# Hybrid trunk: convolution, dense FFN, latent attention and mixture of experts

A Trainium2 kernel in Tile, and a series of changes to it. Each change is traced through the code, then its result is given.

The residual `xT` stays in SBUF while `Stream` brings the weights in chunks, most of them sixteen 128×128 blocks, and splits each into a high and a low part; TensorE sums the products of these parts in PSUM. After a convolution layer with a dense FFN, latent attention runs as four `Pair` objects of two heads each, and a mixture of experts follows, with gathers and accumulating stores by indirect DMA. In the attention part, under `tc.manual_schedule()`, each `emit` is one slot: it calls its items, which mostly issue TensorE work, and then runs the stages that earlier items returned, such as ScalarE and VectorE evacuations. `q_sb`, `k_sb` and `krh` have one buffer each in `mp`, so a pair's first write to one of them waits until the pair before has finished with it. Tile places the semaphores; the slot numbers in `plan` and `lay` set the issue order.

## The inputs

The reference program's inputs, by name, type and shape:

~~~text
x: float32 [1, 512, 1024]
positions: int32 [1, 512]
norm_mix: float32 [2, 1024]
norm_ffn: float32 [2, 1024]
conv_w_in: float32 [1, 1024, 3072]
conv_w: float32 [1, 3, 1024]
conv_w_out: float32 [1, 1024, 1024]
mla_w_down: float32 [1, 1024, 704]
mla_q_a_norm: float32 [1, 384]
mla_kv_a_norm: float32 [1, 256]
mla_w_uq: float32 [1, 384, 1536]
mla_w_ukv: float32 [1, 256, 2048]
mla_q_norm: float32 [1, 192]
mla_k_norm: float32 [1, 192]
mla_w_o: float32 [1, 1024, 1024]
ffn_w_gate: float32 [1, 1024, 2816]
ffn_w_up: float32 [1, 1024, 2816]
ffn_w_down: float32 [1, 2816, 1024]
moe_router: float32 [1, 1024, 8]
moe_w_gate: float32 [1, 8, 1024, 2048]
moe_w_up: float32 [1, 8, 1024, 2048]
moe_w_down: float32 [1, 8, 2048, 1024]
~~~

## The kernel

This version passes the check below. Parts that the changes do not touch are left out, as marked.

~~~python
import math
from contextlib import ExitStack
from functools import partial
from itertools import chain
import concourse.bass as bass
import concourse.tile as tile
from concourse import mybir
from concourse.bass import ds
from concourse._compat import with_exitstack
F32 = mybir.dt.float32
F32R = mybir.dt.float32r
BF16 = mybir.dt.bfloat16
I32 = mybir.dt.int32
AF = mybir.ActivationFunctionType
ALU = mybir.AluOpType
AX = mybir.AxisListType
PSUM = bass.MemoryType.PSUM
DRAM = bass.MemoryType.DRAM
P = 128
T = 512
D = 1024
NB = D // P
TB = T // P
EPS = 1e-6
H = 8
NE = 8
CAPS = (152, 152, 144, 140, 132, 128, 124, 116)
RANKS = (0, 1, 2, 3, 4, 5, 6)
NS = 1
CAP = max(CAPS)
HC = CAP // 2
ROWS = 4 * CAP
NO = NE - NS
NF = 16
CW = 2176
TW = 16
LOADS = 7
PAIRS = ((0, 1), (2, 3), (4, 5), (6,), (7,))
V_MIX0, V_FFN0, V_MIX1, V_FFN1 = 0, 8, 16, 24
V_CONV = 32
V_QA = 56
V_KVA = 59
V_QN = 61
V_KN = 62
NV = 63
class Stream:
# ... lines 47 to 53 left out
    def grow(self, pool, n):
        self.ring = [(pool, n)] * n + self.ring
    def load(self, parts=None):
# ... lines 57 to 59 left out
        t = pool.tile([P, wt], F32, name="w_raw", tag="w_raw", bufs=n)
# ... lines 61 to 70 left out
    def split_hi(self):
        k = self.n_split
        _, w, lo_dt, wt = self.chunks[k]
        hi = self.pool.tile([P, wt], F32R, name="w_hi", tag="w_hi", bufs=self.ahead + 1)
# ... lines 75 to 77 left out
    def split_lo(self):
        k = self.n_lo
        _, w, lo_dt, wt = self.chunks[k]
        lo = self.pool.tile([P, wt], lo_dt, name="w_lo", tag="w_lo", bufs=self.ahead + 1)
# ... lines 82 to 84 left out
    def split(self, parts=None, lag=False):
# ... lines 86 to 92 left out
        hi = self.hi[k] = self.pool.tile([P, wt], F32R, name="w_hi", tag="w_hi", bufs=self.ahead + 1)
        lo = self.lo[k] = self.pool.tile([P, wt], lo_dt, name="w_lo", tag="w_lo", bufs=self.ahead + 1)
# ... lines 95 to 107 left out
    def chunk(self):
# ... lines 109 to 117 left out
        return self.hi[self.k], self.lo[self.k]
    def block(self):
        if self.j == TW:
            self.chunk()
            self.j = 0
        s = slice(self.j * P, (self.j + 1) * P)
        self.j += 1
        return self.hi[self.k][:, s], self.lo[self.k][:, s]
class Blocks:
    def __init__(self, tiles):
        self.tiles = tiles
    def __getitem__(self, idx):
        return self.tiles[idx[1] // 4][idx[0], idx[1] % 4, idx[2]]
@with_exitstack
def hybrid_trunk_kernel(ctx, tc, xT_in, pos_in, vecs_in, rope_g, invf_in, ident_in, cst_in, info_in, dslot_in,
# ... lines 133 to 139 left out
    cpool = ctx.enter_context(tc.tile_pool(name="cpool", bufs=1))
    spool = ctx.enter_context(tc.tile_pool(name="spool", bufs=2))
    dram = ctx.enter_context(tc.tile_pool(name="dram", bufs=1, space=DRAM))
# ... lines 143 to 151 left out
    def right(c, name):
        return c.enter_context(tc.tile_pool(name=name, bufs=1, side="right"))
    xtctx = ExitStack()
    xT = right(xtctx, "xtpool").tile([P, NB, T], F32, name="xT")
# ... lines 156 to 159 left out
    vec = cpool.tile([P, NV], F32, name="vec")
# ... lines 161 to 170 left out
    ident = cpool.tile([P, P], F32, name="ident")
    ones = cpool.tile([P, P], F32, name="ones")
    nc.vector.memset(ones, 1.0)
    mhalf = cpool.tile([P, 16], F32, name="mhalf")
    nc.vector.memset(mhalf, -0.5)
    ones_b = cpool.tile([P, P], BF16, name="ones_b")
    nc.vector.memset(ones_b, 1.0)
    ident_b = cpool.tile([P, P], BF16, name="ident_b")
    tri = cpool.tile([P, P], BF16, name="tri")
    mask_b = cpool.tile([P, P], BF16, name="mask_b")
    info = cpool.tile([P, TB, 3 + 3 * NE], BF16, name="info")
    rest = cpool.tile([P, 76 + NE + NO + CAP], F32, name="rest")
    dslot = cpool.tile([P, 2], F32, name="dslot")
    rhl = cpool.tile([P, NB, 2 * NE], F32R, name="rhl")
    def constants(pool):
        nc.sync.dma_start(ident, ident_in)
        tri_f = pool.tile([P, P], F32, name="trif", bufs=1)
        nc.sync.dma_start(tri_f, cst_in[:, 0:P])
        mask_f = pool.tile([P, P], F32, name="maskf", bufs=1)
        nc.sync.dma_start(mask_f, cst_in[:, P:2 * P])
        rt = pool.tile([P, NB, NE], F32, name="rt", bufs=1)
        nc.sync.dma_start(rt, router_in)
        inf = pool.tile([P, TB, 3], F32, name="inf", bufs=1)
# ... lines 194 to 203 left out
        zero = pool.tile([P, T], F32, name="zero", tag="t1")
# ... lines 205 to 216 left out
    def col(i):
        return vec[:, i:i + 1]
    def rows3(pss, n, xh, xl, xb=None):
        at = [(ps, kc) for ps in pss for kc in range(n)]
        while at:
            m = min(len(at), TW - ws.j % TW)
            part, at = at[:m], at[m:]
            w = [ws.block() for _ in part]
            if xb is None:
                for (ps, kc), (wh, wl) in zip(part, w):
                    mm(ps, wh, xh[:, kc, :], start=kc == 0, stop=False)
                    mm(ps, wh, xl[:, kc, :], start=False, stop=False)
                    mm(ps, wl, xh[:, kc, :], start=False, stop=kc == n - 1)
                continue
            for (ps, kc), (wh, _) in zip(part, w):
                mm(ps, wh, xh[:, kc, :], start=kc == 0, stop=False)
                mm(ps, wh, xl[:, kc, :], start=False, stop=False)
            for (ps, kc), (_, wl) in zip(part, w):
                mm(ps, wl, xb[:, kc, :], start=False, stop=kc == n - 1)
# ... lines 236 to 242 left out
    def quarter(part, i, dt=F32R):
        return xpool.tile([P, 4, T], dt, name=f"x{part}{i}", tag=f"x{part}{i}")
    def arena(part):
        return Blocks([quarter(part, i) for i in range(2)])
    def new_xs():
        return arena("h"), arena("l"), xpool.tile([P, T], F32, name="acc")
    def sumsq(acc, kb, src, pool):
        if kb == 0:
            act(acc, src, AF.Square)
        else:
            sq = pool.tile([P, T], F32, name="sq", tag="sq")
            act(sq, src, AF.Square)
            tt(acc, acc, sq, ALU.add)
    def split_x(xs, kb, g, pool, xb=None):
        xh, xl, acc = xs
        act(xh[:, kb, :], xT[:, kb, :], AF.Copy, scale=col(g + kb))
# ... lines 259 to 262 left out
    def tok_sums(ps, acc):
        for tb in range(TB):
            mm(ps[:, tb:tb + 1], acc[:, tb * P:(tb + 1) * P], ones[:, 0:1], start=True, stop=True)
    rctx = ExitStack()
    rope_pool = rctx.enter_context(tc.tile_pool(name="rope", bufs=1))
    with tc.tile_pool(name="dn", bufs=1) as dn, tc.tile_pool(name="dt", bufs=2) as dt, \
            tc.tile_pool(name="dps", bufs=8, space=PSUM) as dps:
        def psum():
            return dps.tile([P, T], F32, name="ps", tag="ps")
        def norm_bcast(acc):
            ps = psum()
            mm(ps, ones, acc, start=True, stop=True)
            m = dt.tile([P, T], F32, name="t1")
            ts(m, ps, 1.0 / D, EPS, op0=ALU.mult, op1=ALU.add)
            r = dt.tile([P, T], F32, name="rb")
            rsqrt(r, m, dt.tile([P, T], F32, name="t2"))
# ... lines 279 to 281 left out
        warm = dt.tile([P, T], BF16, name="warm", bufs=1)
# ... lines 283 to 287 left out
        xb = dn.tile([P, NB, T], BF16, name="xb")
# ... lines 289 to 305 left out
        gh = dn.tile([P, 11, T], F32R, name="ah")
        gl = dn.tile([P, 11, T], F32R, name="al")
        gb = dn.tile([P, 11, T], BF16, name="ab")
        vpad = [dn.tile([P, T + 2], F32, name=f"vp{i}") for i in range(2)]
        for t in vpad:
            nc.vector.memset(t[:, 0:2], 0.0)
        for i in range(NB):
# ... lines 313 to 315 left out
            if i == 0:
                r = norm_bcast(xs[2])
                r2 = dn.tile([P, T], F32, name="r2")
                tt(r2, r, r, ALU.mult)
            c = dt.tile([P, T], F32, name="t1")
# ... lines 321 to 323 left out
            y = dt.tile([P, T], F32, name="t2")
# ... lines 325 to 327 left out
            b = dt.tile([P, T], F32, name="t1")
# ... lines 329 to 337 left out
        xb = dn.tile([P, NB, T], BF16, name="xb")
# ... lines 339 to 344 left out
        for half in range(2):
            ah = dn.tile([P, 11, T], F32R, name="ah")
            al = dn.tile([P, 11, T], F32R, name="al")
            ab = dn.tile([P, 11, T], BF16, name="ab")
            for f in range(11):
# ... lines 350 to 353 left out
                g = dt.tile([P, T], F32, name="t1")
                tt(g, pg, r, ALU.mult)
                act(g, g, AF.Silu)
                u = dt.tile([P, T], F32, name="t2")
# ... lines 358 to 364 left out
            for fos in PAIRS:
                rows = [psum() for _ in fos]
                rows3(rows, 11, ah, al, ab)
                for fo, ps in zip(fos, rows):
                    tt(xT[:, fo, :], ps, xT[:, fo, :], ALU.add)
                    if half == 1:
                        split_x(xs, fo, V_MIX1, dt)
    man = ExitStack()
    man.enter_context(tc.manual_schedule())
# ... lines 374 to 376 left out
    mp = mctx.enter_context(tc.tile_pool(name="mp", bufs=1))
    mps = mctx.enter_context(tc.tile_pool(name="mps", bufs=8, space=PSUM))
    mt = mctx.enter_context(tc.tile_pool(name="mt", bufs=2))
    m1ctx = ExitStack()
    m1 = m1ctx.enter_context(tc.tile_pool(name="m1", bufs=1))
    def psum():
        return mps.tile([P, T], F32, name="ps", tag="ps")
    def small(shape, name, bufs=2):
        return spool.tile([P] + shape, F32, name=name, tag=f"s_{name}", bufs=bufs)
    def bc(ap, shape):
        return ap[:, :, None].to_broadcast(shape)
    def split_ps(hi, lo, ps, g=None):
        if g is None:
            return [lambda: nc.scalar.copy(hi, ps), lambda: tt(lo, ps, hi.bitcast(F32), ALU.subtract)]
        return [lambda: act(hi, ps, AF.Copy, scale=g),
                lambda: stt(lo, ps, g, hi.bitcast(F32), op0=ALU.mult, op1=ALU.subtract)]
    def split_next(n=4):
        k = ws.n_split
        w = ws.chunks[k][1]
        ws.hi[k], ws.lo[k] = [ws.pool.tile([P, CW], dt, name=t, tag=t, bufs=2)
                              for t, dt in (("w_hi", F32R), ("w_lo", ws.chunks[k][2]))]
        ws.n_split += 1
        ws.n_lo += 1
        def step(i):
            c = slice(i * w // n, (i + 1) * w // n)
            hi, raw = ws.hi[k][:, c], ws.raw[k][:, c]
            nc.scalar.copy(hi, raw)
            def low():
                tt(ws.lo[k][:, c], raw, hi.bitcast(F32), ALU.subtract)
                if i == n - 1:
                    del ws.raw[k]
                    if ws.n_raw < ws.raw_limit:
                        list(ws.load())
            return [low]
        return [partial(step, i) for i in range(n)]
    slot, due = [0], []
    def emit(*items):
        now = []
        for f in items:
            for n, stage in enumerate(f() or ()):
                now.append((slot[0] + 1 + n, stage))
        ready = [x for x in due if x[0] <= slot[0]]
        due[:] = [x for x in due if x[0] > slot[0]] + now
        for _, stage in sorted(ready, key=lambda x: x[0]):
            stage()
        slot[0] += 1
    ch = mp.tile([P, 5, T], F32R, name="ch")
    cl = mp.tile([P, 5, T], F32R, name="cl")
    acc_q = m1.tile([P, T], F32, name="acc_q")
    m = cpool.tile([P, 12], F32, name="m12")
    rs = cpool.tile([P, 12], F32, name="rs12")
    r1sq = cpool.tile([P, 4], F32, name="r1sq")
    ssr = cpool.tile([P, 4], F32, name="ssr")
    sc2 = cpool.tile([P, 8], F32, name="sc2")
    r1, s_cq, s_ckv = rs[:, 0:4], rs[:, 4:8], rs[:, 8:12]
    def down_mm():
        ps = psum()
        rows3([ps], NB, xs[0], xs[1])
        return ps
    def first_two():
        pss = [psum() for _ in range(2)]
        w = [[ws.block() for _ in range(NB)] for _ in pss]
        for kcs in (range(NB - 1), (NB - 1,)):
            for ps, blocks in zip(pss, w):
                for kc in kcs:
                    wh, wl = blocks[kc]
                    mm(ps, wh, xs[0][:, kc, :], start=kc == 0, stop=False)
                    mm(ps, wh, xs[1][:, kc, :], start=False, stop=False)
                    mm(ps, wl, xs[0][:, kc, :], start=False, stop=kc == NB - 1)
        return kr_row(pss[0]) + down(0, pss[1])
    def down(i, ps=None):
        ps = ps or down_mm()
        acc = acc_q if i < 3 else acc_kv
        sq = acc if i in (0, 3) else mt.tile([P, T], F32, name="sq", tag="p", bufs=4)
        g = V_QA + i
        def high():
            act(ch[:, i, :], ps, AF.Copy, scale=col(g))
            act(sq, ps, AF.Square)
        def low():
            stt(cl[:, i, :], ps, col(g), ch[:, i, :].bitcast(F32), op0=ALU.mult, op1=ALU.subtract)
            if sq is not acc:
                tt(acc, acc, sq, ALU.add)
        return [high, low]
    def token_scale(c, acc, n):
        ps = psum()
        tok_sums(ps[:, 0:4], acc)
        mc = m[:, c:c + 4]
# ... lines 464 to 473 left out
    def rope(dst, src, nh, which, t0=0, nt=TB, tt=tt):
        t = [tables[:, which, i, t0:t0 + nt, None, :].to_broadcast([P, nt, nh, 32]) for i in range(4)]
        a = mt.tile([P, 4, 32], F32, name="ra", bufs=1).rearrange("p (t h) d -> p t h d", h=nh)
        b = mt.tile([P, 4, 32], F32, name="rb2", bufs=1).rearrange("p (t h) d -> p t h d", h=nh)
# ... lines 478 to 485 left out
    class Pair:
        def __init__(s, hp):
            s.hp = hp
            s.n_h, s.n_o = (0, 1, 2, 4)[hp], (3, 5, 6, 7)[hp]
            s.qT, s.kT, s.qr, s.kr, s.p = {}, {}, {}, {}, {}
        def begin(s):
            s.q_sb = mp.tile([P, TB, 2, 192], F32, name="q_sb")
            s.k_sb = mp.tile([P, TB, 2, P], F32, name="k_sb")
            s.v = [mt.tile([P, TB, 2, P], F32R, name=n) for n in ("vh", "vl")]
            s.ssq, s.ssk = small([TB, 2], "ssq"), small([TB, 2], "ssk")
        def arenas(s):
            s.o = [t[:, 2 * (s.hp % 2):2 * (s.hp % 2) + 2, :] for t in o_ar]
            s.qr = [t[:, 0, :] for t in qk_ar]
            s.kr = [[t[:, 1, :], t[:, 2, :]] for t in qk_ar]
            s.qTl = [t[:, 3, :] for t in qk_ar]
        def kv(s, tb):
            wh, wl = ws.hi[NA + s.n_h], ws.lo[NA + s.n_h]
            t_s = slice(tb * P, (tb + 1) * P)
            ps = psum()
            for kc in range(2):
                w_s = slice(1152 + kc * 512, 1152 + (kc + 1) * 512)
                mm(ps, ch[:, 3 + kc, t_s], wh[:, w_s], start=kc == 0, stop=False)
                mm(ps, ch[:, 3 + kc, t_s], wl[:, w_s], start=False, stop=False)
                mm(ps, cl[:, 3 + kc, t_s], wh[:, w_s], start=False, stop=kc == 1)
            pv = ps.rearrange("p (h k d) -> p h k d", h=2, k=2)
            hi, lo = split_ps(s.v[0][:, tb], s.v[1][:, tb], pv[:, :, 1, :], s_ckv[:, tb:tb + 1])
            def high():
                nc.scalar.copy(s.k_sb[:, tb], pv[:, :, 0, :])
                for h in range(2):
                    junk = mt.tile([P, 192], F32, name="junk", bufs=1)
# ... lines 516 to 518 left out
        def q(s, tb):
# ... lines 520 to 527 left out
            def copy():
                nc.scalar.copy(s.q_sb[:, tb], ps.rearrange("p (h d) -> p h d", h=2))
                for h in range(2):
                    junk = mt.tile([P, 192], F32, name="junk", bufs=1)
                    act(junk, ps[:, h * 192:(h + 1) * 192], AF.Square, accum_out=s.ssq[:, tb, h:h + 1])
            return [copy]
        def k_scales(s):
# ... lines 535 to 543 left out
            s.krh = mp.tile([P, TB, 2, 2, 64], F32, name="krh")
            for h in range(2):
                nc.gpsimd.tensor_tensor(s.krh[:, :, h], kr.to_broadcast([P, TB, 2, 64]),
                                        s_k[:, :, h:h + 1, None].to_broadcast([P, TB, 2, 64]), ALU.mult)
        def k_scaled(s):
            for h in range(2):
                tt(s.k_sb[:, :, h, :], s.k_sb[:, :, h, :], s.a_k[:, :, h:h + 1].to_broadcast([P, TB, P]), ALU.mult)
        def q_rope(s, i):
            if i == 0:
                s.qro = mp.tile([P, TB, 2, 64], F32, name="qro")
            t_s = slice(2 * i, 2 * i + 2)
            rope(s.qro[:, t_s], s.q_sb[:, t_s, :, 128:192], 2, 0, 2 * i, 2, nc.gpsimd.tensor_tensor if s.hp else tt)
        def q_scales(s):
            s_q = small([TB, 2], "s_q")
            ssq = s.ssq
# ... lines 559 to 563 left out
        def transposed(s, dst, src, g=None):
            ps = psum()
            for tb in range(TB):
                nc.tensor.transpose(ps[:, tb * P:(tb + 1) * P], src(tb), ident)
            return split_ps(dst[0], dst[1], ps, g)
        def tr_kr(s, h):
            return s.transposed(s.kr[h], lambda tb: s.krh[:, tb, h].rearrange("p u d -> p (u d)"))
# ... lines 571 to 575 left out
            def high():
                for h in range(2):
                    nc.scalar.copy(s.qr[h][own[h], :], ps[own[h], :])
            def low():
                for h in range(2):
                    tt(s.qr[h][own[1 - h], :], ps[own[h], :], s.qr[h][own[h], :].bitcast(F32), ALU.subtract)
            return [high, low]
        def tr_k(s, h):
            s.kT[h] = [mt.tile([P, T], F32R, name=n) for n in ("kTh", "kTl")]
            return s.transposed(s.kT[h], lambda tb: s.k_sb[:, tb, h, :], col(V_KN))
        def tr_q(s, h):
            s.qT[h] = [mt.tile([P, T], F32R, name="qTh"), s.qTl[h]]
            return s.transposed(s.qT[h], lambda tb: s.q_sb[:, tb, h, 0:P], col(V_QN))
        def scores(s, h, qb):
            n = (qb + 1) * P
            q_s = slice(qb * P, n)
            ps = psum()
            i = 0
            for a, b in ((0, 0), (0, 1), (1, 0)):
                mm(ps[:, 0:n], s.qT[h][a][:, q_s], s.kT[h][b][:, 0:n], start=i == 0, stop=False)
                i += 1
            for k in s.kr[h]:
                mm(ps[:, 0:n], s.qr[h][:, q_s], k[:, 0:n], start=False, stop=False)
            mm(ps[:, q_s], ident_b, mask_b, start=False, stop=True)
            sc = ps[:, 0:n]
            mx, rsum = small([1], "mx", 4), small([1], "rsum", 4)
            sq_ap = s.s_q[:, qb, h:h + 1]
            p = s.p[h, qb] = mt.tile([P, T], F32, name="p", bufs=4)[:, 0:n]
            def high():
                nc.vector.tensor_reduce(mx, sc, axis=AX.X, op=ALU.max)
                ts(mx, mx, sq_ap, -1.0, op0=ALU.mult, op1=ALU.mult)
            def exp():
                act(p, sc, AF.Exp, bias=mx, scale=sq_ap, accum_out=rsum)
            def scale():
                nc.vector.reciprocal(rsum, rsum)
                ts(p, p, rsum, None, op0=ALU.mult)
            return [high, exp, scale]
        def probs(s, h, qb):
            p = s.p.pop((h, qb))
            if qb == 0:
                s.pt = [mp.tile([P, TB, T], F32R, name=n) for n in ("pth", "ptl")]
            n = (qb + 1) * P
            q_s = slice(qb * P, n)
            pt = psum()
            for kb in range(qb + 1):
                nc.tensor.transpose(pt[:, kb * P:(kb + 1) * P], p[:, kb * P:(kb + 1) * P], ident)
            hi, lo = [t[:, 0:qb + 1, q_s] for t in s.pt]
            return split_ps(hi, lo, pt[:, 0:n].rearrange("p (k q) -> p k q", q=P))
        def values(s, h):
            ps = psum()
            vh, vl = s.v
            for kb in range(TB):
# ... lines 628 to 632 left out
        def out_mm(s, ps, fo):
            wh, wl = ws.hi[NA + s.n_o], ws.lo[NA + s.n_o]
            for h in range(2):
                b_s = slice((2 * fo + h) * P, (2 * fo + h + 1) * P)
                mm(ps, wh[:, b_s], s.o[0][:, h, :], start=h == 0, stop=False)
                mm(ps, wh[:, b_s], s.o[1][:, h, :], start=False, stop=False)
                mm(ps, wl[:, b_s], s.o[0][:, h, :], start=False, stop=h == 1)
        def out_row(s, fo):
            ps = psum()
            s.out_mm(ps, fo)
            return [lambda: tt(xT[:, fo, :], ps, xT[:, fo, :], ALU.add)]
    pairs = [Pair(hp) for hp in range(4)]
    p0, p1 = pairs[0:2]
    def tr(p, *names):
        return [partial(getattr(p, "tr_" + n[:-1]), int(n[-1])) if n[-1].isdigit() else getattr(p, "tr_" + n)
                for n in names]
    def kr_row(ps):
        return [lambda: nc.scalar.copy(kr_raw, ps)]
    def kr_transposed():
        pst = psum()
        for tb in range(TB):
            nc.tensor.transpose(pst[:, tb * 64:(tb + 1) * 64], kr_raw[0:64, tb * P:(tb + 1) * P], ident[0:64, 0:64])
        def copy():
            nc.vector.tensor_copy(kr_t, pst[:, 0:256].rearrange("p (t d) -> p t d", t=TB))
        def rest():
            rope(kr, kr_t[:, :, None, :], 1, 1)
            for tb in range(TB):
                junk = mt.tile([P, 192], F32, name="junk", bufs=1)
                act(junk[:, 0:64], kr_t[:, tb, :], AF.Square, accum_out=ssr[:, tb:tb + 1])
            tt(ssr, ssr, r1sq, ALU.mult)
        return [copy, rest]
    def kv_scale():
        token_scale(8, acc_kv, 256)
        tt(sc2[:, 4:8], s_ckv, s_ckv, ALU.mult)
    def q_scale():
        token_scale(4, acc_q, 384)
        tt(sc2[:, 0:4], s_cq, s_cq, ALU.mult)
    kr_raw = mt.tile([P, T], F32, name="kr_raw", tag="p", bufs=4)
    kr_t = m1.tile([P, TB, 64], F32, name="kr_t")
    kr = mp.tile([P, TB, 1, 64], F32, name="kr")
    kv, q = [[[partial(g, tb) for tb in range(TB)] for g in gs] for gs in ([p.kv for p in pairs], [p.q for p in pairs])]
    emit(*split_next())
    emit(first_two)
    emit(partial(token_scale, 0, xs[2], D))
    acc_kv = xpool.tile([P, T], F32, name="acc")
    emit(partial(down, 1))
    emit(kr_transposed)
    emit(*split_next())
    emit(partial(down, 2))
    emit(*split_next())
    p0.begin()
    emit(partial(down, 3))
    emit(partial(down, 4), q_scale)
    w = split_next()
    emit(q[0][0], w[0])
    emit(q[0][1], w[1])
    emit(q[0][2], w[2], kv_scale)
    emit(q[0][3], w[3], partial(p0.q_rope, 0))
# ... lines 691 to 694 left out
    emit(kv[0][0])
    emit(kv[0][1], partial(p0.q_rope, 1))
    emit(kv[0][2], *tr(p0, "q0"))
    emit(kv[0][3], *tr(p0, "q1"))
    p1.begin()
    emit(*tr(p0, "qr"), q[1][0])
    emit(q[1][1], p0.k_scales)
    emit(q[1][2], p0.q_scales)
    emit(q[1][3], p0.k_scaled)
    emit(*tr(p0, "k0"), kv[1][0])
    emit(*tr(p0, "k1", "kr0"))
    emit(kv[1][1])
    emit(kv[1][2])
    m1ctx.close()
    lay = [dict(n=15, S=(0, 1, 2, 3, 7, 8, 9, 10), T=(4, 5, 6, 7, 11, 12, 13, 14), V=11, W=(6, 9, 11, 13)),
           *[dict(n=28, S=(0, 3, 6, 9, 14, 17, 20, 23), T=(4, 7, 10, 13, 18, 21, 24, 27), V=16,
                  W=(4, 6, 7, 8, 17, 21, 22, 24))] * 2,
           dict(n=16, S=(0, 1, 2, 3, 8, 9, 10, 11), T=(4, 5, 6, 7, 12, 13, 14, 15), V=11, W=(3, 5, 7, 9))]
    def later(f, *args):
        return lambda: [partial(f, *args)]
    def plan(hp):
        cur, nxt, prv, y = pairs[hp], pairs[hp + 1] if hp < 3 else None, pairs[hp - 1] if hp else None, lay[hp]
        f = [[] for _ in range(y["n"])]
        def put(i, *fs):
            f[i].extend(fs)
        if prv:
            put(2, partial(prv.values, 1))
            put(0 if nxt else 3, *tr(cur, "k1", "q1"))
            put(1 if nxt else 4, *tr(cur, "kr1"))
        put(y["V"], partial(cur.values, 0))
        for i, (n_s, n_t) in enumerate(zip(y["S"], y["T"])):
            put(n_t, partial(cur.probs, *divmod(i, TB)))
            f[n_s].insert(0 if nxt and hp else len(f[n_s]), partial(cur.scores, *divmod(i, TB)))
        o = [partial(prv.out_row, fo) for fo in range(NB)] if prv else None
        if hp == 0:
            put(0, later(nxt.q_rope, 0))
            put(1, kv[1][3], later(nxt.q_rope, 1))
            put(3, *tr(cur, "kr1"))
            put(4, later(nxt.k_scales))
            put(5, later(nxt.k_scaled))
            put(7, *tr(nxt, "k0"))
            put(9, *tr(nxt, "kr0"), later(nxt.q_scales))
            put(11, *tr(nxt, "q0"))
            put(12, *tr(nxt, "qr"))
        elif nxt:
            put(1, nxt.begin, kv[hp + 1][0])
            put(3, kv[hp + 1][1])
            put(4, kv[hp + 1][2])
            put(5, kv[hp + 1][3])
            put(6, later(nxt.k_scales))
            put(7, q[hp + 1][0])
            put(8, q[hp + 1][1])
            put(10, q[hp + 1][2])
            put(10, later(nxt.k_scaled))
            put(11, q[hp + 1][3])
            put(9, later(nxt.q_rope, 0))
            put(12, later(nxt.q_rope, 1))
            put(13, *tr(nxt, "k0"))
            put(14, *tr(nxt, "kr0"))
            put(17, *tr(nxt, "q0"))
            put(21, later(nxt.q_scales))
            put(23, *tr(nxt, "qr"))
            for i, fo in zip((12, 15, 18, 19, 21, 22, 25, 26), o):
                put(i, fo)
        else:
            for i, fo in zip((5, 6, 7, 9, 13, 14), o):
                put(i, fo)
        return f
    todo = []
    for hp in range(4):
        for i, fs in enumerate(plan(hp)):
            if i in lay[hp]["W"]:
                todo = todo or split_next()
                fs = fs + [todo.pop(0)]
            emit(*fs)
    emit(partial(pairs[2].out_row, 6))
    emit(partial(pairs[2].out_row, 7))
    emit()
    emit(partial(pairs[3].values, 1))
    while due:
        emit()
    acc = xpool.tile([P, T], F32, name="acc")
    mctx.close()
    rctx.close()
    mraw = ctx.enter_context(tc.tile_pool(name="mraw", bufs=1, reuse_waits="tile"))
    wmoe = ctx.enter_context(tc.tile_pool(name="wmoe", bufs=1, reuse_waits="tile"))
    fp = ctx.enter_context(tc.tile_pool(name="fp", bufs=2, reuse_waits="tile"))
    octx, pctx = ExitStack(), ExitStack()
    ot = octx.enter_context(tc.tile_pool(name="ot", bufs=2, reuse_waits="tile"))
    lps = pctx.enter_context(tc.tile_pool(name="lps", bufs=1, space=PSUM, reuse_waits="tile"))
    ops = pctx.enter_context(tc.tile_pool(name="ops", bufs=6, space=PSUM, reuse_waits="tile"))
    plt = lps.tile([P, T], F32, name="plt")
    misc = lps.tile([P, T], F32, name="misc")
    pl = misc[:, 0:64].rearrange("p (t k e) -> p t k e", t=TB, k=2)
    pss = misc[:, 64:64 + TB]
    pc = misc[:, 72:112].rearrange("p (t e) -> p t e", e=NE)
    ws.k, ws.ring, ws.raw_limit = n_dense - 1, [(mraw, 5)] * 5, len(chunks)
# ... lines 792 to 794 left out
    def logits(fo):
        xh, xl = split.pop(fo)
        mm(plt[0:2 * NE, :], rhl[:, fo, :], xh, start=fo == 0, stop=False)
        mm(plt[0:NE, :], rhl[:, fo, 0:NE], xl, start=False, stop=fo == NB - 1)
    ws.pool, ws.ahead, ws.limit, ws.manual = wmoe, 2, len(chunks), True
    pieces = ws.split([256] * 8, True)
    for fo in range(NB):
        ps = ops.tile([P, T], F32, name="ps", tag="ps")
# ... lines 803 to 806 left out
        xh = ot.tile([P, T], F32R, name="xhr", bufs=3)
        xl = ot.tile([P, T], F32R, name="xlr", bufs=3)
# ... lines 809 to 813 left out
        sq = acc if fo == 0 else ot.tile([P, T], F32, name="sq", tag="sq")
# ... lines 815 to 822 left out
    bp = bctx.enter_context(tc.tile_pool(name="bp", bufs=6, side="right", reuse_waits="tile"))
    tr = [[None, quarter(part, 1)] for part in "hl"]
    hps = []
    def rows_mm(i, ps=None):
        hf, tb = divmod(i, TB)
        ps = ps or ops.tile([P, T], F32, name="ps", tag="ps")
        hps.append(ps)
        for j in range(4):
            nc.tensor.transpose(ps[:, j * P:(j + 1) * P], xT[:, hf * 4 + j, tb * P:(tb + 1) * P], ident)
    def rows_ev(i):
        hf, tb = divmod(i, TB)
        hi, lo = tr[0][hf][:, tb, :], tr[1][hf][:, tb, :]
        act(hi, hps[i], AF.Copy, scale=r3[:, tb:tb + 1])
        stt(lo, hps[i], r3[:, tb:tb + 1], hi.bitcast(F32), op0=ALU.mult, op1=ALU.subtract)
    def base(i, copy):
        hf, tb = divmod(i, TB)
        hs = bp.tile([P, T], F32, name="hs")
        copy(hs, hps[i])
        nc.sync.dma_start(out[tb * P:(tb + 1) * P, hf * T:(hf + 1) * T], hs)
# ... lines 842 to 848 left out
    lgt = ot.tile([2 * NE, T], F32, name="lgt", bufs=1)
# ... lines 850 to 861 left out
    idle = lps.tile([P, T], F32, name="plt")
    def keep_warm(n):
        for _ in range(n):
            mm(idle, ones_b, ones_b[:, None, :].to_broadcast([P, TB, P]), start=True, stop=True)
# ... lines 866 to 870 left out
    class Expert:
        def __init__(s, chunk, slot, cap):
            s.chunk, s.slot, s.cap = chunk, slot, cap
            s.nh = 1 if cap <= P else 2
            s.hc = cap // s.nh
        def select(s, p, tbs=range(TB)):
            if 0 in tbs:
                s.oh = fp.tile([P, TB, CAP], BF16, name="oh", bufs=1)
            for tb in tbs:
                nc.gpsimd.tensor_scalar(s.oh[:, tb, 0:s.cap], iota[:, 0:s.cap], p[:, tb], None, op0=ALU.is_equal)
        def find(s, e):
            ps = tps.tile([P, T], F32, name="tp", tag="tp")[:, 0:16].rearrange("p (k h i) -> p k h i", k=2, h=2)
# ... lines 883 to 889 left out
            idf = fp.tile([P, 2, 2], F32, name="idf", bufs=2)[0:s.hc, 0:s.nh]
            s.ids = fp.tile([P, 2, 2], I32, name="ids", bufs=3)[0:s.hc, 0:s.nh]
# ... lines 892 to 898 left out
            s.gate = fp.tile([P, 2], F32, name="gate", bufs=3)[0:s.hc, 0:s.nh]
            nc.vector.tensor_reduce(s.gate, pv[:, 1, :, 0:3], axis=AX.X, op=ALU.add)
            s.gate_ap = lambda hf: s.gate[:, hf:hf + 1]
        def gather(s):
            s.xr = late[0].tile([P, 2, D], F32, name="xr")
            for hf in range(s.nh):
                nc.gpsimd.indirect_dma_start(
                    out=s.xr[0:s.hc, hf, :], out_offset=None, in_=hrow,
                    in_offset=bass.IndirectOffsetOnAxis(ap=s.src(hf), axis=0))
        def hold(s):
            s.xe, s.xb = xe2[:, :, s.slot, :, 0:s.cap], xb2[:, :, s.slot, 0:s.cap]
        def load_mm(s, g):
# ... lines 911 to 913 left out
            ps = tps.tile([P, T], F32, name="tp", tag="tp")
# ... lines 915 to 927 left out
        def hidden_mm(s, f):
            if f == 0:
                s.ae = ep2.tile([P, NF, 2, CAP], F32R, name="ae", bufs=1)[:, :, :, 0:s.cap]
                s.ab = ep2.tile([P, NF, CAP], BF16, name="ab", bufs=1)[:, :, 0:s.cap]
            s.ps = gps.tile([P, 2, T], F32, name="gu", tag="gu")
# ... lines 933 to 939 left out
        def hidden_add(s, f):
            if f % 2 == 0:
                s.p2 = ep2.tile([P, 2, 2, CAP], F32, name="p2")[:, :, :, 0:s.cap]
# ... lines 943 to 945 left out
        def hidden_gate(s):
            s.sg = ep2.tile([P, 2, CAP], F32, name="sg")[:, :, 0:s.cap]
            act(s.sg, s.p2[:, :, 0], AF.Silu)
            nc.gpsimd.tensor_tensor(s.sg, s.sg, s.p2[:, :, 1], ALU.mult)
        def hidden_split(s, i):
            f = slice(2 * i, 2 * i + 2)
            nc.scalar.copy(s.ae[:, f, 0, :], s.sg)
            tt(s.ae[:, f, 1, :], s.sg, s.ae[:, f, 0, :].bitcast(F32), ALU.subtract)
            nc.scalar.copy(s.ab[:, f, :], s.sg)
        def down_mm(s, k):
            hi, lo = s.chunk()
            kq = k % 4
            if s.nh == 1:
                if kq == 0:
                    s.dp = gps.tile([P, 2, T], F32, name="gu", tag="gu")[0:s.cap, 0]
                for j in range(4):
                    for part in range(2):
                        mm(s.dp, s.ae[:, 4 * kq + j, part, :], hi[:, j * T:(j + 1) * T],
                           start=kq + j + part == 0, stop=False)
                for j in range(4):
                    mm(s.dp, s.ab[:, 4 * kq + j, :], lo[:, j * T:(j + 1) * T], start=False, stop=kq + j == 6)
                return
            if kq == 0:
                s.dp = [gps.tile([P, 2, T], F32, name="gu", tag="gu") for _ in range(2)]
            for qs in ((0, 1), (2, 3)) if kq == 3 else ((0, 1, 2, 3),):
                for w, x, n in ((hi, s.ae, 2 * s.cap), (lo, s.ab, s.cap)):
                    for q in qs:
                        for j in range(4):
                            b = j * T + q * P
                            mm(s.dp[q // 2][:, q % 2, 0:n], w[:, b:b + P], x[:, 4 * kq + j],
                               start=w is hi and kq + j == 0, stop=w is lo and kq + j == 6)
        def down_add(s, half):
            if half == 0:
                if s.nh == 1:
                    s.yt = late[0].tile([P, 2, D], F32, name="yt", bufs=1)
                else:
                    s.y = late[0].tile([P, NB, CAP], F32, name="y")[:, :, 0:s.cap]
# ... lines 983 to 985 left out
            for i, ps in enumerate(s.dp):
                p2 = ep2.tile([P, 2, 2, CAP], F32, name="p2")[:, 0, :, 0:s.cap]
# ... lines 988 to 990 left out
        def store_mm(s, g):
            if g == 0:
                s.yt = late[0].tile([P, 2, D], F32, name="yt", bufs=1)
            hf, q = divmod(g, 2)
            s.tp = tps.tile([P, T], F32, name="tp", tag="tp")
            for i in range(4):
                nc.tensor.transpose(s.tp[0:s.hc, i * P:(i + 1) * P], s.y[:, q * 4 + i, hf * s.hc:(hf + 1) * s.hc], ident)
        def store_ev(s, g):
            hf, q = divmod(g, 2)
            act(s.yt[0:s.hc, hf, q * T:(q + 1) * T], s.tp[0:s.hc, :], AF.Copy, scale=s.gate_ap(hf))
        def store(s, hf):
            nc.gpsimd.indirect_dma_start(
                out=out, out_offset=bass.IndirectOffsetOnAxis(ap=s.dst(hf), axis=0),
                in_=s.yt[0:s.hc, hf, :], in_offset=None, compute_op=ALU.add)
    late = []
    ws.grow(ctx.enter_context(tc.tile_pool(name="mraw2", bufs=1, reuse_waits="tile")), 1)
    list(ws.load())
    ep = ctx.enter_context(tc.tile_pool(name="ep", bufs=2, reuse_waits="tile"))
    octx = ExitStack()
    ot = octx.enter_context(tc.tile_pool(name="ot2", bufs=1, reuse_waits="tile"))
    hrow = dram.tile([T, D], F32, name="hrow")
# ... lines 1012 to 1015 left out
    def ot1(shape, name, dt=F32):
        return ot.tile(shape, dt, name=name, tag=name)
# ... lines 1018 to 1034 left out
    rank = cpool.tile(sh3, F32, name="rank")
# ... lines 1036 to 1044 left out
    pos = cpool.tile(sh3, F32, name="pos")
    stt(pos, pc[:, 0:TB, :], 1.0, sel_b, op0=ALU.add, op1=ALU.mult)
    cnt = cpool.tile([P, NE], F32, name="cnt")
# ... lines 1048 to 1054 left out
    xe2 = ep.tile([P, NB, 2, 2, CAP], F32R, name="xe", bufs=1)
    xb2 = ep.tile([P, NB, 2, CAP], BF16, name="xb", bufs=1)
# ... lines 1057 to 1068 left out
    def pick(f, part):
        if part == 0:
            picked[f] = ops.tile([P, T], F32, name="ps", tag="ps")[:, 0:c0]
        for tb in range(TB):
            mm(picked[f], tr[part][f // 4][:, tb, (f % 4) * P:(f % 4 + 1) * P], oh1[:, tb],
               start=part == 0 and tb == 0, stop=part == 1 and tb == TB - 1)
# ... lines 1075 to 1092 left out
    gts = cpool.tile(sh3, F32, name="gts")
# ... lines 1094 to 1099 left out
    def gate_parts(g, e0, e1, rest):
        v = [gv[:, :, e0:e1, i] for i in range(3)]
        nc.vector.tensor_copy(v[0], g)
        tt(rest, g, v[0], ALU.subtract)
        nc.vector.tensor_copy(v[1], rest)
        tt(v[2], rest, v[1], ALU.subtract)
# ... lines 1106 to 1109 left out
    ep2 = ctx.enter_context(tc.tile_pool(name="ep2", bufs=2, reuse_waits="tile"))
    gps = ctx.enter_context(tc.tile_pool(name="gps", bufs=3, space=PSUM, reuse_waits="tile"))
    tps = ctx.enter_context(tc.tile_pool(name="tps", bufs=2, space=PSUM, reuse_waits="tile"))
    def tmp(shape, name):
        return ep2.tile([P] + shape, F32, name=name, tag=name, bufs=1)
    perm, posn = tmp([NO, NO], "perm"), tmp([TB, NO], "posn")
    ids = ep2.tile([P, NO], I32, name="order", bufs=1)
# ... lines 1117 to 1128 left out
    def ranked(dst, src):
        t = tmp([TB, NO, NO], "rk")
        tt(t, src[:, :, None, NS:].to_broadcast([P, TB, NO, NO]), perm[:, None, :, :].to_broadcast([P, TB, NO, NO]),
           ALU.mult)
        nc.vector.tensor_reduce(dst, t, axis=AX.X, op=ALU.add)
    def ranked_gates():
        g = tmp([TB, NO], "gr")
        ranked(g, gts)
        gate_parts(g, NS, NE, tmp([TB, NO], "gl"))
# ... lines 1138 to 1143 left out
    extra = ep2.tile([P, NE + 1], I32, name="extra", bufs=1)
# ... lines 1145 to 1160 left out
    def last_base():
        last.base = late[0].tile([P, 2, D], F32, name="xr")[0:last.cap, 0]
# ... lines 1163 to 1165 left out
        last.row2 = fp.tile([P, 2], I32, name="row2", bufs=1)[0:last.cap]
        at = fp.tile([P, 2], F32, name="row2f", bufs=1)[0:last.cap]
# ... lines 1168 to 1171 left out
    def last_store(q):
        d = slice(q * T, (q + 1) * T)
        if q == 0:
            last.yt = late[0].tile([P, 2, D], F32, name="yt", bufs=1)
# ... lines 1176 to 1245 left out
    tab = dram.tile([NE * ROWS, 16], I32, name="tab")
    any_extra = nc.values_load(extra[0:1, NE:NE + 1], min_val=0, max_val=3)
    with tc.For_i(0, any_extra, 3):
        nc.gpsimd.dma_start(tab, tab_init)
        pay = ep.tile([P, TB, 16], I32, name="pay", bufs=1)
# ... lines 1251 to 1254 left out
        slot = ep.tile(sh3, F32, name="slot", bufs=1)
        tt(adj, adj, ebase, ALU.add)
        tt(slot, pos, adj[:, None, :].to_broadcast(sh3), ALU.add)
        idxf = ep.tile([P, TB, 2], F32, name="idxf", bufs=1)
        for k in range(2):
            w = ep.tile(sh3, F32, name="selk", bufs=1)
            stt(w, rank, float(k), slot, op0=ALU.is_equal, op1=ALU.mult)
            nc.vector.tensor_reduce(idxf[:, :, k], w, axis=AX.X, op=ALU.add)
        idx = ep.tile([P, TB, 2], I32, name="idx", bufs=1)
# ... lines 1264 to 1269 left out
        with tc.For_i(0, NE, 1) as e:
            n_chunk = nc.values_load(extra[0:1, ds(e, 1)], min_val=0, max_val=3)
            with tc.For_i(0, n_chunk, 1) as i:
                tx = ep.tile([HC, 2, 16], I32, name="tx", bufs=1)
                gx = ep.tile([HC, 2], I32, name="gx", bufs=1)
# ... lines 1275 to 1302 left out
def rope_tables(tc, cpool, mt, pos_in, invf_in, rope_g):
# ... lines 1304 to 1308 left out
    rg = cpool.tile([P, 128], F32, name="rg")
    nc.sync.dma_start(rg, rope_g)
    posi = cpool.tile([P, TB], I32, name="posi")
    nc.sync.dma_start(posi, pos_in)
    invf = cpool.tile([P, 32], F32, name="invf")
    nc.sync.dma_start(invf, invf_in)
    posf = cpool.tile([P, TB], F32, name="posf")
    nc.vector.tensor_copy(posf, posi)
    sh = [P, TB, 32]
    ang = mt.tile(sh, F32, name="ang")
    k = mt.tile(sh, F32, name="angk")
# ... lines 1320 to 1331 left out
    sin = mt.tile(sh, F32, name="sin")
    cos = mt.tile(sh, F32, name="cos")
# ... lines 1334 to 1337 left out
    tab = cpool.tile([P, 2, 4, TB, 32], F32, name="ropetab")
# ... lines 1339 to 1346 left out
def _host(inp):
# ... lines 1348 to 1350 left out
    def fm(v):
        return np.ascontiguousarray(v.reshape(-1, P).T)
    def blocks(w):
        k, n = w.shape
        return w.reshape(k // P, P, n // P, P).transpose(2, 0, 1, 3)
    def pack(b):
        b = b.reshape(-1, TW, P, P)
        return b.transpose(0, 2, 1, 3).reshape(-1, P, TW * P)
    x = a["x"][0]
    xT = np.ascontiguousarray(x.T.reshape(NB, P, T).transpose(1, 0, 2))
    pos = np.ascontiguousarray(a["positions"].reshape(TB, P).T)
    qn, kn = a["mla_q_norm"][0], a["mla_k_norm"][0]
    vecs = np.concatenate([fm(a["norm_mix"][0]), fm(a["norm_ffn"][0]), fm(a["norm_mix"][1]), fm(a["norm_ffn"][1]),
                           fm(a["conv_w"][0][0]), fm(a["conv_w"][0][1]), fm(a["conv_w"][0][2]),
                           fm(a["mla_q_a_norm"][0]), fm(a["mla_kv_a_norm"][0]), fm(qn[:128]), fm(kn[:128])], 1)
    assert vecs.shape == (P, NV)
    rope_g = np.ascontiguousarray(np.broadcast_to(np.concatenate([qn[128:], kn[128:]])[None], (P, 128)))
    invf = np.ascontiguousarray(np.broadcast_to(
        (10000.0 ** (-np.arange(0, 64, 2) / 64.0)).astype(f)[None], (P, 32)))
    ident = np.eye(P, dtype=f)
    ci = blocks(a["conv_w_in"][0])
    ci = np.stack([ci[8:16], ci[16:24], ci[0:8]], 1)
    ci = np.concatenate([ci[0].transpose(1, 0, 2, 3).reshape(-1, P, P), ci[1:].reshape(-1, P, P)])
    co = blocks(a["conv_w_out"][0]).reshape(-1, P, P)
    g, u, d = (blocks(a[n][0]) for n in ("ffn_w_gate", "ffn_w_up", "ffn_w_down"))
    ff = []
    for h in range(2):
        s = slice(11 * h, 11 * h + 11)
        ff.append(np.stack([g[s], u[s]], 1).reshape(-1, P, P))
        ff.append(d[:, s].reshape(-1, P, P))
    wd = a["mla_w_down"][0]
    md = blocks(np.concatenate([wd[:, 640:], wd[:, 640:], wd[:, :640]], 1)).reshape(-1, P, P)
    w_a = pack(np.concatenate([ci, co] + ff + [md]))
    uq = a["mla_w_uq"][0].reshape(3, P, 4, 384).transpose(2, 1, 0, 3).reshape(4, P, 1152)
    ukv = a["mla_w_ukv"][0].reshape(2, P, 4, 512).transpose(2, 1, 0, 3).reshape(4, P, 1024)
    w_hp = np.concatenate([uq, ukv], 2)
    w_o = blocks(a["mla_w_o"][0]).reshape(NB, 4, 2, P, P).transpose(1, 0, 2, 3, 4)
    w_o = pack(w_o.reshape(-1, P, P))
    router = np.ascontiguousarray(a["moe_router"][0].reshape(NB, P, NE).transpose(1, 0, 2))
    w_moe = np.empty((NE, 24, P, TW * P), f)
    for e in range(NE):
        g, u = (blocks(a[n][0, e]) for n in ("moe_w_gate", "moe_w_up"))
        w_moe[e, :16] = pack(np.stack([g, u], 1).reshape(-1, P, P))
        w_moe[e, 16:] = (a["moe_w_down"][0, e].reshape(4, 4, P, 2, T).transpose(3, 0, 2, 1, 4).reshape(8, P, TW * P))
    w_moe = w_moe.reshape(NE * 24, P, TW * P)
    tri = np.triu(np.ones((P, P), f), 1)
    causal = np.where(np.arange(P)[None, :] <= np.arange(P)[:, None], 0.0, -1e30).astype(f)
    ebase = np.broadcast_to((np.arange(NE) * ROWS - 1).astype(f)[None], (P, NE))
    lower = np.arange(NE)[None, :] < np.arange(NE)[:, None]
    least = np.broadcast_to(np.where(lower, f(0), np.finfo(f).tiny).reshape(1, 64), (P, 64))
    tok = np.arange(T, dtype=f).reshape(TB, P).T
    iota = np.broadcast_to(np.arange(1, CAP + 1, dtype=f)[None], (P, CAP))
    info = np.zeros((P, TB, 3), f)
# ... lines 1404 to 1408 left out
    place = np.broadcast_to(np.array(RANKS, f)[None], (P, NO))
    cst = np.ascontiguousarray(np.concatenate([tri, causal, ebase, least, tok, short, place, iota], 1))
    tab = np.zeros((NE * ROWS, 16), np.int32)
    tab[:, 1] = T + np.arange(NE * ROWS) % CAP
# ... lines 1413 to 1415 left out
def kernel(**inputs):
# ... lines 1417 to 1422 left out
    for name, a in _host(inputs).items():
        a = _np.ascontiguousarray(a)
        arrays[name] = a
        args[name] = nc.dram_tensor(name, a.shape, mybir.dt.from_np(a.dtype), kind="ExternalInput").ap()
    args["out"] = nc.dram_tensor("out", (T + CAP, D), F32, kind="ExternalOutput").ap()
    with _tile.TileContext(nc) as tc:
        hybrid_trunk_kernel(tc, **args)
    r = _run(nc, [arrays], core_ids=[0])
    return _np.ascontiguousarray(r.results[0]["out"][:T]).reshape(1, T, D)
~~~

## The check

Each version is built for the chip and then run in the instruction-level simulator with its race detector on. The run must end, and the outputs must be finite and agree with the reference within bounds. A version can fail by a data race (a PSUM bank conflict among them), a semaphore race, a deadlock, NaN or inf, wrong values, a read of memory that it has not written, or a refusal by the build. The simulator fills memory that was never written with NaN and refuses most reads of bytes that still belong to an earlier tile. Tile gives a tile its slot at its first write; tiles of one tag take their slots in the order in which the code first writes them, while other ready work may be reordered; a deadlock over slots is found when the kernel is built.

## Change 1, to the kernel above

~~~diff
--- before.py
+++ after.py
@@ -727,13 +727,15 @@
             f[n_s].insert(0 if nxt and hp else len(f[n_s]), partial(cur.scores, *divmod(i, TB)))
         o = [partial(prv.out_row, fo) for fo in range(NB)] if prv else None
         if hp == 0:
-            put(0, later(nxt.q_rope, 0))
-            put(1, kv[1][3], later(nxt.q_rope, 1))
+            for i, tb in ((0, 1), (2, 2), (4, 3)):
+                put(i, q[1][tb])
             put(3, *tr(cur, "kr1"))
-            put(4, later(nxt.k_scales))
-            put(5, later(nxt.k_scaled))
+            put(1, later(nxt.k_scales))
+            put(3, later(nxt.k_scaled))
+            put(5, later(nxt.q_rope, 0))
             put(7, *tr(nxt, "k0"))
-            put(9, *tr(nxt, "kr0"), later(nxt.q_scales))
+            put(8, later(nxt.q_rope, 1), *tr(nxt, "kr0"))
+            put(9, later(nxt.q_scales))
             put(11, *tr(nxt, "q0"))
             put(12, *tr(nxt, "qr"))
         elif nxt:
~~~

In the first pair's plan, `kv[1][3]` gives way to `q[1][1]` to `q[1][3]`, and the next pair's `k_scales`, `k_scaled`, `q_rope` and `tr_kr(0)` move to other slots. Two things are to be checked: whether all four token blocks of `p1`'s `k_sb`, `v` and `ssk` are written before they are read, and whether `p0`'s `krh` is last read before `p1`'s `k_scales` writes its own.

`kv(s, tb)` fills one token block per call: `s.v[0][:, tb]`, `s.v[1][:, tb]`, `s.k_sb[:, tb]` and that block's square sums in `ssk`. For `p1`, the emits ahead of the plans issue `kv[1][0]`, `kv[1][1]` and `kv[1][2]`. Of `kv` and `q` calls, the plan of `hp == 0` now adds only `q[1][1]` to `q[1][3]`, a second time, and `elif nxt` starts at `hp` 1, where `kv[hp + 1]` is `kv[2]`. Block 3 therefore has no writer, and 2 of the 8 `ssk` values of each partition stay unwritten.

`put(1, later(nxt.k_scales))` runs in slot 2, while `tr_kr(1)` reads `p0`'s `krh` in slot 3. `krh` has one buffer in `mp`, so the GpSimd write waits for those transposes. They need `p0`'s own tile, `ident` and a PSUM tile, nothing that the waiting write makes, so this is only a wait.

The `krh` products take `s_k` for all `TB` = 4 blocks. `k_scales` must therefore read `ssk` first, and block 3 of it is memory that nothing has written.

Verdict: it reads memory that it has not written, or goes out of bounds.

Result: the version read memory that it had not written, or went out of bounds.

~~~text
RuntimeError: Attempt to read data for sbuf tensor ssk_3924 (id: 379) accessed memory that's partially uninitialized
~~~

## Change 2, to the kernel above

~~~diff
--- before.py
+++ after.py
@@ -727,13 +727,14 @@
             f[n_s].insert(0 if nxt and hp else len(f[n_s]), partial(cur.scores, *divmod(i, TB)))
         o = [partial(prv.out_row, fo) for fo in range(NB)] if prv else None
         if hp == 0:
-            put(0, later(nxt.q_rope, 0))
-            put(1, kv[1][3], later(nxt.q_rope, 1))
+            put(1, q[1][3])
             put(3, *tr(cur, "kr1"))
-            put(4, later(nxt.k_scales))
-            put(5, later(nxt.k_scaled))
+            put(1, later(nxt.k_scales))
+            put(3, later(nxt.k_scaled))
+            put(5, later(nxt.q_rope, 0))
             put(7, *tr(nxt, "k0"))
-            put(9, *tr(nxt, "kr0"), later(nxt.q_scales))
+            put(8, later(nxt.q_rope, 1), *tr(nxt, "kr0"))
+            put(9, later(nxt.q_scales))
             put(11, *tr(nxt, "q0"))
             put(12, *tr(nxt, "qr"))
         elif nxt:
~~~

In the first pair's plan, `q[1][3]` takes the place of `kv[1][3]`, and the next pair's `k_scales`, `k_scaled`, `q_rope` and `tr_kr(0)` move to other slots. Two things are to be checked: whether `tr_kr(1)` of `p0` reads `krh` before `k_scales` of `p1` first writes its successor, and whether token block 3 of `p1`'s `k_sb`, `v` and `ssk` is written before its readers.

`krh` is an `mp` tile with one buffer. `put(1, later(nxt.k_scales))` returns a stage, so `p1`'s `k_scales` runs in slot 2; `put(3, *tr(cur, "kr1"))` calls `p0`'s `tr_kr(1)` in slot 3. The GpSimd write of the new `krh` is thus issued one slot before the old one is last read. Tile holds it until the slot is free, and the operands of TensorE's transposes are `p0`'s tile, `ident` and a PSUM tile, none of them made by the held write. The order costs a wait and closes no circle.

Token block 3 of `p1` is filled by `kv(s, tb)` with `tb` 3 alone, since each call touches only `[:, tb]`. The emits before the plans issue `kv[1][0]`, `kv[1][1]` and `kv[1][2]`; slot 1 now holds `q[1][3]`, already issued before; later plans issue `kv[2]` and `kv[3]`. No call remains for that block.

In slot 2 `k_scales` forms `s_k` over all `TB` = 4 blocks, as its `[P, TB, 2, 64]` products require. It reads `ssk` while the 2 values of block 3 were never written.

Verdict: it reads memory that it has not written, or goes out of bounds.

Result: the version read memory that it had not written, or went out of bounds.

~~~text
RuntimeError: Attempt to read data for sbuf tensor ssk_3924 (id: 379) accessed memory that's partially uninitialized
~~~

## Change 3, to the kernel above

~~~diff
--- before.py
+++ after.py
@@ -697,14 +697,12 @@
     emit(kv[0][2], *tr(p0, "q0"))
     emit(kv[0][3], *tr(p0, "q1"))
     p1.begin()
-    emit(*tr(p0, "qr"), q[1][0])
-    emit(q[1][1], p0.k_scales)
-    emit(q[1][2], p0.q_scales)
-    emit(q[1][3], p0.k_scaled)
-    emit(*tr(p0, "k0"), kv[1][0])
-    emit(*tr(p0, "k1", "kr0"))
-    emit(kv[1][1])
-    emit(kv[1][2])
+    emit(*tr(p0, "qr"), kv[1][0])
+    emit(kv[1][1], p0.k_scales)
+    emit(kv[1][2], p0.q_scales)
+    emit(kv[1][3], p0.k_scaled)
+    emit(q[1][0], *tr(p0, "k0"))
+    emit(*tr(p0, "kr0", "k1"))
     m1ctx.close()
     lay = [dict(n=15, S=(0, 1, 2, 3, 7, 8, 9, 10), T=(4, 5, 6, 7, 11, 12, 13, 14), V=11, W=(6, 9, 11, 13)),
            *[dict(n=28, S=(0, 3, 6, 9, 14, 17, 20, 23), T=(4, 7, 10, 13, 18, 21, 24, 27), V=16,
~~~

Before the plans, the emits now issue all four `kv[1]` blocks first and then `q[1][0]`, while the first pair's plan stays as it was. Two things are to be checked: whether `p0`'s last accesses to `k_sb`, in `k_scaled` and `tr_k`, precede `kv[1][0]`'s first write of `p1`'s `k_sb`, and whether every token block of `p1`'s `q_sb` and `ssq` is written before `q_rope`, `q_scales` and `tr_q`.

`k_sb` has `bufs=1` in `mp`, so `p1`'s first write needs the slot that `p0`'s tile holds. `emit` calls its items, then runs due stages. `kv[1][0]`'s `high`, which opens with `nc.scalar.copy(s.k_sb[:, tb], pv[:, :, 0, :])`, is thus issued in the slot of `kv[1][1]`. `p0`'s `k_scaled` is called two emits after that, `tr_k(0)` three and `tr_k(1)` four.

Under `tc.manual_schedule()` each engine keeps the code's order, and the Trainium skill (PSUM) gives ScalarE and VectorE strict FIFO queues. The copy waits with 0 of 1 slots free. The slot is freed after `tr_k(1)`, which reads what `k_scaled` writes. `k_scaled` on VectorE stands behind `kv[1][0]`'s `lo`, which reads `hi`. ScalarE makes that `hi` behind the waiting copy. The circle is closed.

Of `q[1]` only `q[1][0]` is still emitted, so blocks 1 to 3 of `q_sb` and `ssq` have no writer although `q_rope` reads block 1. That would appear only in a run; the slot deadlock stops the build first.

Verdict: it deadlocks.

Result: the version deadlocked.

~~~text
DeadlockException: Deadlock detected!
Tile w_raw_4339 (needed by I-4340, InstDMACopy from kernel.py::64) is waiting for a slot of tag 'w_raw' (without tag= or offset=, a tile's tag is its name) of pool 'rpool' (bufs=2); all of that tag's slots are held by w_raw_3710, w_raw_3855.
Tile k_sb_3920 (needed by I-3968, InstTensorCopy from kernel.py::513) is waiting for a slot of tag 'k_sb' (without tag= or offset=, a tile's tag is its name) of pool 'mp' (bufs=1); all of that tag's slots are held by k_sb_3674.
If the tiles on a line above must be live at the same time, raise bufs= for their tag or give some of them another tag.
  line 1426, in kernel: with _tile.TileContext(nc) as tc:
~~~

## Change 4, to the kernel above

~~~diff
--- before.py
+++ after.py
@@ -433,19 +433,8 @@
         ps = psum()
         rows3([ps], NB, xs[0], xs[1])
         return ps
-    def first_two():
-        pss = [psum() for _ in range(2)]
-        w = [[ws.block() for _ in range(NB)] for _ in pss]
-        for kcs in (range(NB - 1), (NB - 1,)):
-            for ps, blocks in zip(pss, w):
-                for kc in kcs:
-                    wh, wl = blocks[kc]
-                    mm(ps, wh, xs[0][:, kc, :], start=kc == 0, stop=False)
-                    mm(ps, wh, xs[1][:, kc, :], start=False, stop=False)
-                    mm(ps, wl, xs[0][:, kc, :], start=False, stop=kc == NB - 1)
-        return kr_row(pss[0]) + down(0, pss[1])
-    def down(i, ps=None):
-        ps = ps or down_mm()
+    def down(i):
+        ps = down_mm()
         acc = acc_q if i < 3 else acc_kv
         sq = acc if i in (0, 3) else mt.tile([P, T], F32, name="sq", tag="p", bufs=4)
         g = V_QA + i
@@ -646,7 +635,8 @@
     def tr(p, *names):
         return [partial(getattr(p, "tr_" + n[:-1]), int(n[-1])) if n[-1].isdigit() else getattr(p, "tr_" + n)
                 for n in names]
-    def kr_row(ps):
+    def kr_row():
+        ps = down_mm()
         return [lambda: nc.scalar.copy(kr_raw, ps)]
     def kr_transposed():
         pst = psum()
@@ -672,39 +662,41 @@
     kr = mp.tile([P, TB, 1, 64], F32, name="kr")
     kv, q = [[[partial(g, tb) for tb in range(TB)] for g in gs] for gs in ([p.kv for p in pairs], [p.q for p in pairs])]
     emit(*split_next())
-    emit(first_two)
+    emit(kr_row)
     emit(partial(token_scale, 0, xs[2], D))
     acc_kv = xpool.tile([P, T], F32, name="acc")
-    emit(partial(down, 1))
+    emit(partial(down, 3))
     emit(kr_transposed)
     emit(*split_next())
-    emit(partial(down, 2))
+    emit(partial(down, 4))
+    emit()
+    emit()
+    emit(partial(down, 0))
+    emit(kv_scale)
     emit(*split_next())
     p0.begin()
-    emit(partial(down, 3))
-    emit(partial(down, 4), q_scale)
+    emit(partial(down, 1))
+    emit(kv[0][0])
+    emit(kv[0][1])
+    emit(partial(down, 2))
     w = split_next()
-    emit(q[0][0], w[0])
-    emit(q[0][1], w[1])
-    emit(q[0][2], w[2], kv_scale)
-    emit(q[0][3], w[3], partial(p0.q_rope, 0))
+    emit(kv[0][2], w[0])
+    emit(kv[0][3], w[1])
     o_ar = [quarter(part, 0) for part in "hl"]
     qk_ar = [quarter(part, 1) for part in "hl"]
     for p in pairs:
         p.arenas()
-    emit(kv[0][0])
-    emit(kv[0][1], partial(p0.q_rope, 1))
-    emit(kv[0][2], *tr(p0, "q0"))
-    emit(kv[0][3], *tr(p0, "q1"))
+    emit(q[0][0], q_scale, w[2])
+    emit(q[0][1], p0.k_scales, w[3])
+    emit(q[0][2])
+    emit(q[0][3], p0.k_scaled)
     p1.begin()
-    emit(*tr(p0, "qr"), q[1][0])
-    emit(q[1][1], p0.k_scales)
-    emit(q[1][2], p0.q_scales)
-    emit(q[1][3], p0.k_scaled)
-    emit(*tr(p0, "k0"), kv[1][0])
-    emit(*tr(p0, "k1", "kr0"))
-    emit(kv[1][1])
+    emit(kv[1][0])
+    emit(*tr(p0, "k0", "k1"), partial(p0.q_rope, 0), partial(p0.q_rope, 1))
+    emit(*tr(p0, "kr0", "q0"), kv[1][1], p0.q_scales)
+    emit(*tr(p0, "qr", "kr1", "q1"))
     emit(kv[1][2])
+    emit(kv[1][3])
     m1ctx.close()
     lay = [dict(n=15, S=(0, 1, 2, 3, 7, 8, 9, 10), T=(4, 5, 6, 7, 11, 12, 13, 14), V=11, W=(6, 9, 11, 13)),
            *[dict(n=28, S=(0, 3, 6, 9, 14, 17, 20, 23), T=(4, 7, 10, 13, 18, 21, 24, 27), V=16,
@@ -727,13 +719,14 @@
             f[n_s].insert(0 if nxt and hp else len(f[n_s]), partial(cur.scores, *divmod(i, TB)))
         o = [partial(prv.out_row, fo) for fo in range(NB)] if prv else None
         if hp == 0:
-            put(0, later(nxt.q_rope, 0))
-            put(1, kv[1][3], later(nxt.q_rope, 1))
-            put(3, *tr(cur, "kr1"))
-            put(4, later(nxt.k_scales))
-            put(5, later(nxt.k_scaled))
+            for i, tb in ((0, 0), (2, 1), (4, 2), (5, 3)):
+                put(i, q[1][tb])
+            put(1, later(nxt.k_scales))
+            put(3, later(nxt.k_scaled))
+            put(5, later(nxt.q_rope, 0))
             put(7, *tr(nxt, "k0"))
-            put(9, *tr(nxt, "kr0"), later(nxt.q_scales))
+            put(8, later(nxt.q_rope, 1), *tr(nxt, "kr0"))
+            put(9, later(nxt.q_scales))
             put(11, *tr(nxt, "q0"))
             put(12, *tr(nxt, "qr"))
         elif nxt:
@@ -1379,7 +1372,7 @@
         ff.append(np.stack([g[s], u[s]], 1).reshape(-1, P, P))
         ff.append(d[:, s].reshape(-1, P, P))
     wd = a["mla_w_down"][0]
-    md = blocks(np.concatenate([wd[:, 640:], wd[:, 640:], wd[:, :640]], 1)).reshape(-1, P, P)
+    md = blocks(np.concatenate([wd[:, 640:], wd[:, 640:], wd[:, 384:640], wd[:, :384]], 1)).reshape(-1, P, P)
     w_a = pack(np.concatenate([ci, co] + ff + [md]))
     uq = a["mla_w_uq"][0].reshape(3, P, 4, 384).transpose(2, 1, 0, 3).reshape(4, P, 1152)
     ukv = a["mla_w_ukv"][0].reshape(2, P, 4, 512).transpose(2, 1, 0, 3).reshape(4, P, 1024)
~~~

The change drops `first_two`, computes the kv down rows before the q rows, reorders `md`'s columns, and reschedules the first two pairs' `kv` and `q` work. Two things are to be checked: whether `ws.block` hands `kr_row` and each `down` the columns that `md` packs for them, and whether `p0`'s `k_sb`, `q_sb` and `krh` are last read before `p1` first writes its own.

`rows3([ps], NB, xs[0], xs[1])` draws 8 blocks per row, and `ws.block` hands them out in order. `md` packs six rows: the doubled `wd[:, 640:]`, two of `wd[:, 384:640]`, three of `wd[:, :384]`. The emits call `kr_row`, then `down` with 3, 4, 0, 1, 2. Row and caller match, `col(V_QA + i)` still follows `i`, and 3 and 0 still open their sums. `kv_scale` comes four slots after `down(4)` and `q_scale` three after `down(2)`, whose last stages run after two.

`k_sb`, `q_sb` and `krh` have one buffer each. `tr_k(0)` and `tr_k(1)` are called in the emit after `kv[1][0]`; calls precede due stages, so both come before `high` copies into `p1`'s `k_sb`.

`p0`'s `tr_kr(1)` and `tr_q(1)` share one emit, three before plan slot 0. `q[1][0]` first copies into `q_sb` in slot 1, and `p1`'s `k_scales` runs in slot 2, after `kv[1][3]`'s `high` in slot 0. Each first write waits only on reads issued before it.

Verdict: it passes the check.

Result: the version passed the check.

## Change 5, to the kernel above

~~~diff
--- before.py
+++ after.py
@@ -697,14 +697,14 @@
     emit(kv[0][2], *tr(p0, "q0"))
     emit(kv[0][3], *tr(p0, "q1"))
     p1.begin()
-    emit(*tr(p0, "qr"), q[1][0])
-    emit(q[1][1], p0.k_scales)
-    emit(q[1][2], p0.q_scales)
-    emit(q[1][3], p0.k_scaled)
-    emit(*tr(p0, "k0"), kv[1][0])
-    emit(*tr(p0, "k1", "kr0"))
-    emit(kv[1][1])
-    emit(kv[1][2])
+    emit(*tr(p0, "qr"), kv[1][0])
+    emit(kv[1][1], p0.k_scales)
+    emit(kv[1][2], p0.q_scales)
+    emit(kv[1][3], p0.k_scaled)
+    emit(*tr(p0, "k0"), q[1][0])
+    emit(*tr(p0, "kr0", "k1"))
+    emit(q[1][1])
+    emit(q[1][2])
     m1ctx.close()
     lay = [dict(n=15, S=(0, 1, 2, 3, 7, 8, 9, 10), T=(4, 5, 6, 7, 11, 12, 13, 14), V=11, W=(6, 9, 11, 13)),
            *[dict(n=28, S=(0, 3, 6, 9, 14, 17, 20, 23), T=(4, 7, 10, 13, 18, 21, 24, 27), V=16,
@@ -727,13 +727,14 @@
             f[n_s].insert(0 if nxt and hp else len(f[n_s]), partial(cur.scores, *divmod(i, TB)))
         o = [partial(prv.out_row, fo) for fo in range(NB)] if prv else None
         if hp == 0:
-            put(0, later(nxt.q_rope, 0))
-            put(1, kv[1][3], later(nxt.q_rope, 1))
-            put(3, *tr(cur, "kr1"))
-            put(4, later(nxt.k_scales))
-            put(5, later(nxt.k_scaled))
+            for i, tb in ((0, 0), (2, 1), (4, 2), (5, 3)):
+                put(i, q[1][tb])
+            put(1, later(nxt.k_scales))
+            put(3, later(nxt.k_scaled))
+            put(5, later(nxt.q_rope, 0))
             put(7, *tr(nxt, "k0"))
-            put(9, *tr(nxt, "kr0"), later(nxt.q_scales))
+            put(8, later(nxt.q_rope, 1), *tr(nxt, "kr0"))
+            put(9, later(nxt.q_scales))
             put(11, *tr(nxt, "q0"))
             put(12, *tr(nxt, "qr"))
         elif nxt:
~~~

Before the plans, `kv[1]` blocks are now issued ahead of `q[1]` blocks; the first pair's plan issues `q[1]` blocks, moves `p1`'s preparation and omits `tr(cur, "kr1")`. Two things are to be checked: whether `p0`'s `kr[1]` is written before `scores` of head 1 reads it, and whether `p0`'s `k_scaled` and `tr_k` finish with `k_sb` before `kv[1][0]` first writes `p1`'s.

`s.kr = [[t[:, 1, :], t[:, 2, :]] for t in qk_ar]`, so `kr[1]` is slices 1 and 2 of the second arena tile, written by `tr_kr(1)`. For `p0` the names left are `q0`, `q1`, `qr`, `k0`, `kr0` and `k1`, and the `kr1` under `if prv` starts at `hp` 1. `scores` of head 1, in slots 7 to 10, therefore reads slices that nothing has written by then. That is a fault of the run, and the build comes first.

`k_sb` has one slot in `mp`. `kv[1][0]`'s `high` opens with a ScalarE copy into `p1`'s `k_sb` and is issued in the slot of `emit(kv[1][1], p0.k_scales)`. `p0`'s `k_scaled` follows two emits later, `tr_k(0)` three, `tr_k(1)` four.

The copy waits with 0 of 1 slots free, until `tr_k(1)` has read. `tr_k` needs `k_scaled`. On VectorE `k_scaled` is behind `kv[1][0]`'s `lo`, which needs its `hi`, and ScalarE holds that `hi` behind the copy, since under `tc.manual_schedule()` each engine keeps the code's order. No member of this circle can move.

Verdict: it deadlocks.

Result: the version deadlocked.

~~~text
DeadlockException: Deadlock detected!
Tile w_raw_4408 (needed by I-4409, InstDMACopy from kernel.py::64) is waiting for a slot of tag 'w_raw' (without tag= or offset=, a tile's tag is its name) of pool 'rpool' (bufs=2); all of that tag's slots are held by w_raw_3710, w_raw_3855.
Tile k_sb_3920 (needed by I-3968, InstTensorCopy from kernel.py::513) is waiting for a slot of tag 'k_sb' (without tag= or offset=, a tile's tag is its name) of pool 'mp' (bufs=1); all of that tag's slots are held by k_sb_3674.
If the tiles on a line above must be live at the same time, raise bufs= for their tag or give some of them another tag.
  line 1429, in kernel: with _tile.TileContext(nc) as tc:
~~~
